# A change to a kernel

A Trainium2 kernel in Tile. Each change is traced through the code before it is run; then its result is given, and at the end why.

## The inputs

From the reference program:

~~~python
D_MODEL = 2048
BATCH = 1
SEQ = 256
DEPTH = 1
N_BRANCH = 4
BRANCH_WIDTH = D_MODEL // 4
LRU_WIDTH = BRANCH_WIDTH
LRU_BLOCKS = 8
LRU_BLOCK_DIM = LRU_WIDTH // LRU_BLOCKS
LRU_CONV = 4
LRU_C = 8.0
POOL_WIDTH = BRANCH_WIDTH
POOL_WINDOWS = (2, 4, 8, 16)
POOL_GROUPS = 4
POOL_GROUP_DIM = POOL_WIDTH // POOL_GROUPS
SCONV_WIDTH = BRANCH_WIDTH
SCONV_K = 3
ATTN_HEADS = 8
HEAD_DIM = BRANCH_WIDTH // ATTN_HEADS
ATTN_WIDTH = ATTN_HEADS * HEAD_DIM
Q_BLOCK = 128
D_FF = 4 * D_MODEL
EPS = 1e-6
IN_SIZES = (LRU_WIDTH, POOL_WIDTH, 3 * SCONV_WIDTH, 3 * ATTN_WIDTH, ATTN_HEADS, N_BRANCH * D_MODEL)
N_IN = sum(IN_SIZES)
HEAD_DIM_2 = 128
DIL_GROUPS = ((128, 1), (512, 4), (2048, 16))
HEADS_PER_DIL_GROUP = 4
N_HEADS_A = HEADS_PER_DIL_GROUP * len(DIL_GROUPS)
N_HEADS_B = 4
WIDTH_A = N_HEADS_A * HEAD_DIM_2
WIDTH_B = N_HEADS_B * HEAD_DIM_2
A_OUT = HEADS_PER_DIL_GROUP * HEAD_DIM_2
D_IN = 3 * WIDTH_A + 3 * WIDTH_B + 2 * D_MODEL
D_FF_2 = 5632
CONV_WIDTH = 3
def setup_inputs(seed=0):
    out = dict(first_inputs(seed))
    for name, value in second_inputs(seed + 1).items():
        if name != "x":
            out[name + "_2"] = value
    return out
def setup_inputs(seed=0):
    import zlib
    import numpy as np
    out = dict(_drawn_inputs(seed))
    spreads = {}
    factors = {'lru_br': 40.266, 'lru_bi': 28.859, 'q_norm_g': 4.137, 'k_norm_g': 4.253, 'conv_b_2': 8.0}
    for name, (base, spread) in spreads.items():
        noise = np.random.default_rng([zlib.crc32(name.encode()), seed]).standard_normal(out[name].shape)
        drawn = base * np.exp(spread * noise) if base else spread * noise
        out[name] = __import__('jax').numpy.asarray(drawn.astype(out[name].dtype))
    for name, factor in factors.items():
        out[name] = (out[name] * factor).astype(out[name].dtype)
    return out
~~~

## The kernel

This version passes the check below. Parts that the changes do not touch are left out, as marked.

~~~python
import math
from contextlib import ExitStack
import numpy as np
import concourse.bass as bass
import concourse.tile as tile
from concourse import mybir
from concourse._compat import with_exitstack
F32 = mybir.dt.float32
F32R = mybir.dt.float32r
AF = mybir.ActivationFunctionType
ALU = mybir.AluOpType
P = 128
SEQ = 256
D = 2048
NT = D // P
EPS = 1e-6
NEG = -1e30
FF1 = 8192
FF2 = 5632
C1 = [8] * 8
C2 = [8, 8, 8, 8, 6, 6]
HD2 = 128
SCALE2 = 1.0 / math.sqrt(HD2)
NRAW = 3
NHI = 7
NLO = 6
NGRAN = 54
WIDTH = 2
def _units(w, gk, nb):
    k, n = w.shape
    a = w.reshape(k // (gk * P), gk, P, n // (nb * P), nb * P)
    return np.ascontiguousarray(a.transpose(3, 0, 2, 1, 4)).reshape(-1, P, gk * nb * P)
def _chunk_units(w, chunks):
    outs, o = [], 0
    for c in chunks:
        outs.append(_units(w[o:o + c * P], c, 2).reshape(-1))
        o += c * P
    return np.concatenate(outs)
def _chan(v):
    return np.asarray(v).reshape(-1, P).T
VEC = {}
def _vec_layout():
    o = 0
    for name, n in (
        ("norm_mix_g", 16), ("norm_mlp_g", 16), ("lru_w", 16), ("lru_b", 4), ("lru_br", 4),
        ("lru_bi", 4), ("lru_lam", 4), ("pool_scale", 4), ("sconv_w", 12), ("q_g", 1), ("k_g", 1),
        ("forget_b", 1), ("g_mix_pre_2", 16), ("g_mix_post_2", 16), ("g_ffn_pre_2", 16),
        ("g_ffn_post_2", 16), ("conv_w_2", 264), ("conv_b_2", 88),
    ):
        VEC[name] = (o, n)
        o += n
    return o
NVEC = _vec_layout()
def _pack(inp):
    i = {k: np.asarray(v) for k, v in inp.items()}
    a = {}
    def acts(x):
        t = x.reshape(SEQ, -1).T
        return np.ascontiguousarray(t.reshape(-1, P, SEQ).transpose(1, 0, 2)).reshape(P, -1)
# ... lines 60 to 92 left out
    def head(m, h):
        return m[:, h * P:(h + 1) * P]
# ... lines 95 to 107 left out
    up = i["w_up_2"][0]
    up = np.stack([up[:, :FF2].reshape(D, 44, P), up[:, FF2:].reshape(D, 44, P)], 2).reshape(D, -1)
# ... lines 110 to 113 left out
    vec = np.zeros((P, NVEC), np.float32)
    def put(name, m):
        o, n = VEC[name]
        vec[:, o:o + n] = m
# ... lines 118 to 126 left out
    put("q_g", np.tile(i["q_norm_g"][0], 2)[:, None])
    put("k_g", np.tile(i["k_norm_g"][0], 2)[:, None])
# ... lines 129 to 160 left out
    def tri384(m):
        return np.concatenate([m[:P, :P], m[P:, :]], 1)
# ... lines 163 to 181 left out
class Group:
    def __init__(self, kind, nb, units, hl, evac, need=None, pair=False):
        self.kind, self.nb, self.units, self.hl, self.evac = kind, nb, units, hl, evac
        self.need, self.pair = need, pair
        self.nkt = sum(k for _, k in units)
class Unit:
    def __init__(self, ap, width):
        self.ap, self.width = ap, width
class Slot:
    def __init__(self, g, u, k0, nk, gk0):
        self.g, self.u, self.k0, self.nk, self.gk0 = g, u, k0, nk, gk0
        self.first = self.last = False
class Builder:
    def __init__(self, tc, ctx, a, out):
        self.tc, self.nc, self.a, self.out = tc, tc.nc, a, out
        pool = lambda name, **kw: ctx.enter_context(tc.tile_pool(name=name, **kw))
        self.cp = pool("cp", bufs=1)
        self.wp = pool("wp", bufs=1)
        self.gp = pool("gp", bufs=1)
        self.tp = pool("tp", bufs=1)
        self.pp = pool("pp", bufs=1, space=bass.MemoryType.PSUM)
        self.side, self.late = [], []
        self.n = 0
    def gran(self, shape=(P, 2, SEQ), dt=F32):
        self.n += 1
        return self.gp.tile(list(shape), dt, name=f"g{self.n}", tag="g", bufs=NGRAN)
    def tmp(self, shape=(P, 2, SEQ), dt=F32, tag="t", bufs=3):
        self.n += 1
        return self.tp.tile(list(shape), dt, name=f"t{self.n}", tag=tag, bufs=bufs)
    def small(self, n=2):
        self.n += 1
        return self.tp.tile([P, n], F32, name=f"s{self.n}", tag="s", bufs=24)
    def ps(self):
        self.n += 1
        return self.pp.tile([P, 512], F32, name=f"m{self.n}", tag="m", bufs=4)
    def load(self, src):
        t = self.gran(src.shape)
        self.nc.sync.dma_start(t, src)
        return t
    def vec(self, name, j=0):
        o, n = VEC[name]
        return self.vecs[:, o + j:o + j + 1]
# ... lines 224 to 248 left out
    def run(self, groups):
        nc = self.nc
        slots, units = self.slots(groups)
        st = {"dma": 0, "hi": 0, "lo": 0}
        def dma():
            if st["dma"] == len(units):
                return
            u = units[st["dma"]]
            st["dma"] += 1
            self.n += 1
            u.t = self.wp.tile([P, u.width], F32, name=f"wr{self.n}", tag="raw", bufs=NRAW)
            nc.sync.dma_start(u.t, u.ap)
        def hi():
            if st["hi"] == len(slots):
                return
            s = slots[st["hi"]]
            st["hi"] += 1
            w = s.g.nb * P
            s.src = s.u.t[:, s.k0 * w:(s.k0 + s.nk) * w]
            self.n += 1
            s.hi = self.wp.tile([P, s.nk * w], F32R, name=f"wh{self.n}", tag="hi", bufs=NHI)
            nc.scalar.copy(s.hi, s.src)
        def lo():
            if st["lo"] == len(slots):
                return
            s = slots[st["lo"]]
            st["lo"] += 1
            w = s.g.nb * P
            self.n += 1
            s.lo = self.wp.tile([P, s.nk * w], F32R, name=f"wl{self.n}", tag="lo", bufs=NLO)
            nc.vector.tensor_tensor(s.lo, s.src, s.hi, op=ALU.subtract)
            if s.u.last is s:
                dma()
        self.prologue(dma)
        while st["dma"] < NRAW:
            dma()
        hi()
        for i in range(NHI - 1):
            if st["hi"] < NHI - 1:
                hi()
            if st["lo"] < NLO - 1:
                lo()
            self.pump()
        ended = []
        for s in slots:
            g = s.g
            while len(g.hl) < s.gk0 + s.nk or (s.first and g.need and not g.need()):
                assert self.late or self.side
                self.pump()
            if s.first:
                self.n += 1
                g.ps = self.pp.tile([P, 2, 512], F32, name=f"mm{self.n}", tag="mm", bufs=2)
            self.matmuls(s)
            new = [e for e in (x.evac(x.ps) for x in ended) if self.step(e)]
            self.pump()
            hi()
            lo()
            self.late += [e for e in new if self.step(e)]
            ended = [g] if s.last else []
        self.late += [e.evac(e.ps) for e in ended]
        while self.late or self.side:
            self.pump()
    def matmuls(self, s):
        nc, g, hi, lo = self.nc, s.g, s.hi, s.lo
        w = g.nb * P
        for j in range(s.nk):
            kt = s.gk0 + j
            x = g.hl[kt]
            first, last = kt == 0, kt == g.nkt - 1
            if g.kind == "as":
                for t in range(2):
                    xh, xl = x[:, t * P:(t + 1) * P], x[:, SEQ + t * P:SEQ + (t + 1) * P]
                    o = g.ps[:, t, :]
                    nc.tensor.matmul(o, xh, hi[:, j * w:(j + 1) * w], start=first, stop=False)
                    nc.tensor.matmul(o, xh, lo[:, j * w:(j + 1) * w], start=False, stop=False)
                    nc.tensor.matmul(o, xl, hi[:, j * w:(j + 1) * w], start=False, stop=last)
                continue
            for b in range(g.nb):
                o = g.ps[:, b, :]
                h = hi[:, j * w + b * P:j * w + (b + 1) * P]
                l = lo[:, j * w + b * P:j * w + (b + 1) * P]
                if g.kind == "fold":
                    o = o[:, 0:SEQ]
                    nc.tensor.matmul(o, h, x[:, 0:SEQ], start=first, stop=False)
                    nc.tensor.matmul(o, h, x[:, SEQ:], start=False, stop=False)
                    nc.tensor.matmul(o, l, x[:, 0:SEQ], start=False, stop=last)
                else:
                    nc.tensor.matmul(o, h, x, start=first, stop=False)
                    nc.tensor.matmul(o[:, SEQ:], l, x[:, 0:SEQ], start=False, stop=last)
    def step(self, g):
        try:
            next(g)
            return True
        except StopIteration:
            return False
    def pump(self):
        self.late = [g for g in self.late if self.step(g)]
        head = self.side[:WIDTH]
        keep = [g for g in head if self.step(g)]
        self.side = keep + self.side[len(head):]
    def split_act(self, hl, src, scale=None):
        nc = self.nc
        if scale is None:
            nc.scalar.copy(hl[:, 0:SEQ], src)
            nc.vector.tensor_tensor(hl[:, SEQ:], src, hl[:, 0:SEQ], op=ALU.subtract)
        else:
            nc.scalar.activation(hl[:, 0:SEQ], src, AF.Copy, scale=scale)
            nc.vector.scalar_tensor_tensor(hl[:, SEQ:], src, scale, hl[:, 0:SEQ], op0=ALU.mult, op1=ALU.subtract)
    def split_to(self, lst, srcs):
        nc = self.nc
        hls = []
        for src, g in srcs:
            hl = self.hl_tile()
            if g is None:
                nc.scalar.copy(hl[:, 0:SEQ], src)
            else:
                nc.scalar.activation(hl[:, 0:SEQ], src, AF.Copy, scale=g)
            hls.append(hl)
        yield
        for (src, g), hl in zip(srcs, hls):
            if g is None:
                nc.vector.tensor_tensor(hl[:, SEQ:], src, hl[:, 0:SEQ], op=ALU.subtract)
            else:
                nc.vector.scalar_tensor_tensor(hl[:, SEQ:], src, g, hl[:, 0:SEQ], op0=ALU.mult, op1=ALU.subtract)
            lst.append(hl)
    def hl_tile(self):
        return self.gran((P, 2 * SEQ), F32R)
    def sum_ps(self, ps, dst, nb=2):
        nc = self.nc
        t = self.tmp()
        nc.scalar.copy(t[:, 0:nb], ps[:, 0:nb, SEQ:])
        yield
        nc.vector.tensor_tensor(dst, ps[:, 0:nb, 0:SEQ], t[:, 0:nb], op=ALU.add)
    def add_ps(self, ps, acc):
        nc = self.nc
        t = self.tmp()
        nc.scalar.copy(t, ps[:, :, SEQ:])
        yield
        nc.vector.tensor_tensor(acc, acc, t, op=ALU.add)
        nc.vector.tensor_tensor(acc, acc, ps[:, :, 0:SEQ], op=ALU.add)
    def sq_acc(self, st, src):
        nc = self.nc
        t = self.gran() if st.get("acc") is None else self.tmp()
        nc.scalar.activation(t, src, AF.Square)
        yield
        if st.get("acc") is None:
            st["acc"] = t
        else:
            nc.vector.tensor_tensor(st["acc"], st["acc"], t, op=ALU.add)
    def rstd(self, st):
        nc = self.nc
        acc = st["acc"]
        ps = self.ps()
        for t in range(2):
            for h in range(2):
                nc.tensor.matmul(ps[:, 2 * t:2 * t + 2], acc[:, h, t * P:(t + 1) * P], self.ones[:, 0:2],
                                 start=h == 0, stop=h == 1)
        v, y, u = self.small(), self.small(), self.small()
        nc.vector.tensor_scalar(v, ps[:, 0:4:2], 1.0 / D, EPS, op0=ALU.mult, op1=ALU.add)
        nc.scalar.activation(u, v, AF.Sqrt)
        nc.vector.reciprocal(y, u)
        self.newton(y, v, u)
        st["tok"] = y
        yield
        b = self.gran((P, 2, P))
        for t in range(2):
            nc.vector.tensor_scalar(b[:, t], self.ones, y[:, t:t + 1], None, op0=ALU.mult)
        ps2 = self.ps()
        for t in range(2):
            nc.tensor.matmul(ps2[:, t * P:(t + 1) * P], b[:, t], self.ident, start=True, stop=True)
        row = self.gran()
        nc.scalar.copy(row[:, 0], ps2[:, 0:SEQ])
        nc.scalar.copy(row[:, 1], ps2[:, 0:SEQ])
        st["row"] = row
        yield
    def newton(self, y, v, u):
        nc = self.nc
        nc.vector.tensor_tensor(u, y, y, op=ALU.mult)
        nc.vector.tensor_tensor(u, u, v, op=ALU.mult)
        nc.vector.tensor_scalar(u, u, -0.5, 1.5, op0=ALU.mult, op1=ALU.add)
        nc.vector.tensor_tensor(y, y, u, op=ALU.mult)
    def prologue(self, dma):
        nc, a = self.nc, self.a
        self.vecs = self.cp.tile([P, NVEC], F32, name="vecs")
        nc.sync.dma_start(self.vecs, a["vec"])
        x = [self.gran() for _ in range(8)]
        ax = a["x"].rearrange("p (t n s) -> p t n s", n=2, s=SEQ)
        def loadx(q):
            for t in range(2 * q, 2 * q + 2):
                nc.sync.dma_start(x[t], ax[:, t])
        loadx(0)
        dma()
        base = self.cp.tile([P, a["c_base"].shape[1]], F32, name="base")
        nc.sync.dma_start(base, a["c_base"])
        loadx(1)
        loadx(2)
        dma()
        loadx(3)
        self.ident = base[:, 0:P]
        self.ones = base[:, P:2 * P]
        self.inv = base[:, 2 * P:2 * P + 16]
        self.selw = base[:, 2 * P + 16:2 * P + 160]
        self.hmask = base[:, 2 * P + 160:2 * P + 168]
        self.st1 = {}
        def prep():
            for t in range(8):
                for j in range(2):
                    hl = self.hl_tile()
                    self.split_act(hl, x[t][:, j], self.vec("norm_mix_g", 2 * t + j))
                    self.xn1.append(hl)
                yield
            for t in range(8):
                yield from self.sq_acc(self.st1, x[t])
            yield from self.rstd(self.st1)
            x.clear()
        self.side.append(prep())
    def normed(self, st, ps, dst, nb=2):
        yield from self.sum_ps(ps, dst, nb)
        while "row" not in st:
            yield
        self.nc.vector.tensor_tensor(dst, dst, st["row"][:, 0:nb], op=ALU.mult)
    def block1(self):
        nc, a = self.nc, self.a
        G = []
        self.xn1 = xn = []
        st = None
# ... lines 475 to 477 left out
        done = {"n": 0}
        def side(gen):
            def wrapped():
                yield from gen
                done["n"] += 1
            self.side.append(wrapped())
        def proj(lst, starts):
            def evac(ps):
                t = self.gran()
                yield from self.normed(self.st1, ps, t)
                lst.append(t)
                for n, fn in starts:
                    if len(lst) == n:
                        side(fn())
            return evac
        def evac_f(ps):
            t = self.gran()
            self.selt = [self.load(a["c_selt"][:, i * 512:(i + 1) * 512]) for i in range(2)]
            self.caus = self.load(a["c_caus"])
            yield from self.normed(self.st1, ps, t[:, 0:1], 1)
            f.append(t)
            side(self.attn1(qk, f, v))
        def evac_v(ps):
            while "tok" not in self.st1:
                yield
            for t in range(2):
                o = self.gran((P, 512))
                nc.scalar.activation(o, ps[:, t], AF.Copy, scale=self.st1["tok"][:, t:t + 1])
                v.append(o)
            self.wlru = [self.load(a["w_lru"][:, i * 512:(i + 1) * 512]) for i in range(2)]
            self.wpool = self.load(a["w_pool"])
        def us(ap, per, nk):
            return [[(ap[g * per + j], nk) for j in range(per)] for g in range(ap.shape[0] // per)]
        lru = lambda: self.lru(xs)
        starts = [(2, lru)] + [(3 + g // 2, (lambda g=g: self.pool(xs, g, g + 1))) for g in (1, 3)]
        starts = [(2, lru), (3, lambda: self.pool(xs, 0)), (4, lambda: self.pool(xs, 1))]
        starts += [(7, lambda: self.sconv(xs, 0)), (10, lambda: self.sconv(xs, 1))]
        for u in us(a["w_v"], 4, 4):
            G.append(Group("as", 4, u, xn, evac_v))
        for u in us(a["w_qk"], 2, 8):
            G.append(Group("ws", 2, u, xn, proj(qk, [])))
        for u in us(a["w_f"], 1, 16):
            G.append(Group("ws", 1, u, xn, evac_f))
        for u in us(a["w_xs"], 2, 8):
            G.append(Group("ws", 2, u, xn, proj(xs, starts)))
        gate = {}
        self.merged = merged = []
        macc = {}
        def evac_gate(j, k):
            def evac(ps):
                t = self.gran()
                yield from self.normed(self.st1, ps, t)
                gate[j, k] = t
            return evac
        def evac_branch(j, k):
            def evac(ps):
                g = gate.pop((j, k))
                nc.scalar.activation(g, g, AF.Sigmoid)
                yield
                if k == 0:
                    macc[j] = self.gran()
                    nc.vector.tensor_tensor(macc[j], ps[:, :, 0:SEQ], g, op=ALU.mult)
                else:
                    nc.vector.tensor_tensor(g, ps[:, :, 0:SEQ], g, op=ALU.mult)
                    nc.vector.tensor_tensor(macc[j], macc[j], g, op=ALU.add)
                if k == 0 and j >= 6:
                    ax = a["x"].rearrange("p (t n s) -> p t n s", n=2, s=SEQ)
                    for q in range(4 * j - 24, 4 * j - 20):
                        self.x[q] = self.load(ax[:, q])
                if k == 3:
                    yield
                    m = macc.pop(j)
                    yield from self.split_to(merged, [(m[:, b], None) for b in range(2)])
            return evac
        NSIDE = 6
        gu, bu = us(a["w_gate"], 2, 8), us(a["w_branch"], 1, 4)
        AHEAD = 2
# ... lines 555 to 565 left out
        def evac_out(t):
            def evac(ps):
                yield from self.add_ps(ps, self.x[t])
                yield
                yield from self.split_to(u1, [(self.x[t][:, b], self.vec("norm_mlp_g", 2 * t + b)) for b in range(2)])
                yield from self.sq_acc(self.st2, self.x[t])
                if t == 7:
                    self.side.append(self.rstd(self.st2))
            return evac
        for t, u in enumerate(us(a["w_out"], 2, 8)):
            G.append(Group("ws", 2, u, merged, evac_out(t)))
        hid = [[] for _ in C1]
        self.st3 = {}
        self.xn2 = []
        def evac_up(c):
            def evac(ps):
                s, h = self.tmp(tag="v", bufs=4), self.tmp(tag="v", bufs=4)
                yield from self.normed(self.st2, ps, s)
                nc.vector.scalar_tensor_tensor(h, s, 0.0, s, op0=ALU.max, op1=ALU.mult)
                yield
                yield from self.split_to(hid[c], [(h[:, b], None) for b in range(2)])
            return evac
        def evac_down(c, t):
            def evac(ps):
                yield from self.add_ps(ps, self.x[t])
                if c == len(C1) - 1:
                    yield
                    yield from self.split_to(self.xn2, [(self.x[t][:, b], self.vec("g_mix_pre_2", 2 * t + b)) for b in range(2)])
                    yield from self.sq_acc(self.st3, self.x[t])
                    if t == 7:
                        self.side.append(self.rstd(self.st3))
            return evac
        up = us(a["w_up"], 2, 8)
# ... lines 599 to 606 left out
        ui = 0
# ... lines 608 to 616 left out
    def lru(self, xs):
# ... lines 618 to 631 left out
        us = []
# ... lines 633 to 685 left out
        xs[0] = xs[1] = None
    def emit_y(self, k, t, src, scale=None):
        hl = self.hl_tile()
        self.split_act(hl, src, scale)
        self.y[k][t] = hl
    def pool(self, xs, half):
        nc = self.nc
        x = xs[2 + half]
        for j in range(2):
            g = 2 * half + j
            src = x[:, j]
            s = None
            for d in range(g + 1):
                k = 1 << d
                n = self.gran((P, SEQ))
                nc.vector.tensor_tensor(n[:, k:], src[:, k:], src[:, :SEQ - k], op=ALU.add)
                nc.vector.tensor_copy(n[:, 0:k], src[:, 0:k])
                src = n
                if d % 2:
                    yield
            win = 2 << g
            pl = self.tmp((P, SEQ), tag="h", bufs=3)
            nc.vector.scalar_tensor_tensor(pl, src, 1.0 / win, x[:, j], op0=ALU.mult, op1=ALU.subtract)
            e = self.small(16)
            nc.vector.tensor_tensor(e[:, 0:win - 1], src[:, 0:win - 1], self.inv[:, 0:win - 1], op=ALU.mult)
            nc.vector.tensor_tensor(pl[:, 0:win - 1], e[:, 0:win - 1], x[:, j, 0:win - 1], op=ALU.subtract)
            yield
            ps = self.ps()
            nc.tensor.matmul(ps[:, 0:SEQ], self.wpool[:, g * P:(g + 1) * P], pl, start=True, stop=True)
            yield
            self.emit_y(1, g, ps[:, 0:SEQ], self.vec("pool_scale", g))
            yield
        xs[2 + half] = None
    def sconv(self, xs, half):
        nc = self.nc
        a, b, c = xs[4 + 3 * half], xs[5 + 3 * half], xs[6 + 3 * half]
        flat = [a[:, 0], a[:, 1], b[:, 0], b[:, 1], c[:, 0], c[:, 1]]
        for j in range(2):
            t = 2 * half + j
            gb, gc, xc = flat[3 * j:3 * j + 3]
            v = self.tmp((P, SEQ), tag="h", bufs=3)
            o = self.gran((P, SEQ))
            nc.vector.tensor_tensor(v, gc, xc, op=ALU.mult)
            nc.vector.tensor_scalar(o, v, self.vec("sconv_w", 8 + t), None, op0=ALU.mult)
            yield
            for k in (1, 2):
                nc.vector.scalar_tensor_tensor(o[:, k:], v[:, :SEQ - k], self.vec("sconv_w", (2 - k) * 4 + t),
                                               o[:, k:], op0=ALU.mult, op1=ALU.add)
            nc.vector.tensor_tensor(o, o, gb, op=ALU.mult)
            yield
            self.emit_y(2, t, o)
            yield
        for q in range(3):
            xs[4 + 3 * half + q] = None
    def attn1(self, qk, f, v):
        nc = self.nc
        H = 8
# ... lines 743 to 756 left out
        L, X = lx[:, 0], lx[:, 1]
# ... lines 758 to 761 left out
        yield
        ps = self.ps()
        for t in range(4):
            sq = self.tmp()
            nc.scalar.activation(sq, qk[t], AF.Square)
            for j in range(2):
                i = 2 * t + j
                c0 = 16 - 2 * i
                nc.tensor.matmul(ps[:, 0:SEQ], self.selw[:, c0:c0 + P], sq[:, j], start=i == 0, stop=i == 7)
            yield
        vv, r = self.gran(), self.gran()
# ... lines 773 to 791 left out
        for t in range(4):
# ... lines 793 to 795 left out
            for hh in range(2):
# ... lines 797 to 808 left out
                S = self.ps()
# ... lines 810 to 834 left out
        for i, (lo, hi) in enumerate(((0, P), (P, 384))):
# ... lines 836 to 840 left out
        for i, (lo, hi) in enumerate(((0, P), (P, 384))):
            nc.scalar.activation(e[:, lo:hi], e[:, lo:hi], AF.Exp, bias=ng[:, i:i + 1], accum_out=sm[:, i:i + 1])
        return e, sm
    def rowscale(self, e, r):
        for i, (lo, hi) in enumerate(((0, P), (P, 384))):
            self.nc.vector.tensor_scalar(e[:, lo:hi], e[:, lo:hi], r[:, i:i + 1], None, op0=ALU.mult)
    def transp(self, e):
        nc = self.nc
        ps = self.ps()
        for i in range(3):
            nc.tensor.transpose(ps[:, i * P:(i + 1) * P], e[:, i * P:(i + 1) * P], self.ident)
        yield
        pt = self.gran((P, 384))
        nc.vector.tensor_copy(pt, ps[:, 0:384])
        yield
        return pt
    def pv(self, y, v, pt, first, last):
        nc = self.nc
        nc.tensor.matmul(y[:, 0:SEQ], v[:, 0], pt[:, 0:SEQ], start=first, stop=False)
        nc.tensor.matmul(y[:, P:SEQ], v[:, 1], pt[:, SEQ:384], start=False, stop=last)
    def block2(self):
        nc, a = self.nc, self.a
        G = []
        xn, st = self.xn2, self.st3
        self.y2 = [[None] * 4, [None] * 4]
        v, cur, bms = [], [], {}
        done = {"n": 0}
        def side(gen):
            def wrapped():
                yield from gen
                done["n"] += 1
            self.side.append(wrapped())
        def us(ap, per, nk):
            return [[(ap[g * per + j], nk) for j in range(per)] for g in range(ap.shape[0] // per)]
        def evac_v(ps):
            while "tok" not in st:
                yield
            if not v:
                self.stick_c = [self.load(a["c_stick"][:, 0:512]), self.load(a["c_stick"][:, 512:640])]
            for t in range(2):
                o = self.gran((P, 512))
                nc.scalar.activation(o, ps[:, t], AF.Copy, scale=st["tok"][:, t:t + 1])
                v.append(o)
        def evac_qk(i):
            def evac(ps):
                t = self.gran()
                yield from self.normed(st, ps, t)
                cur.append(t)
                if i < 4:
                    side(self.stick(i, t, v))
                    cur.clear()
                    return
                s = (i - 4) // 3
                if len(cur) == 1:
                    bms[s] = [self.load(a["c_bm"][4 * g + s]) for g in range(3)]
                if len(cur) == 3:
                    side(self.dil(s, list(cur), v, bms.pop(s)))
                    cur.clear()
            return evac
# ... lines 900 to 910 left out
        def evac_gate(j, k):
            def evac(ps):
                t = self.gran()
                yield from self.normed(st, ps, t)
                gate[j, k] = t
            return evac
        def evac_branch(j, k):
            def evac(ps):
                g = gate.pop((j, k))
                nc.scalar.activation(g, g, AF.Sigmoid)
                yield
                if k == 0:
                    macc[j] = self.gran()
                    nc.vector.tensor_tensor(macc[j], ps[:, :, 0:SEQ], g, op=ALU.mult)
                else:
                    nc.vector.tensor_tensor(g, ps[:, :, 0:SEQ], g, op=ALU.mult)
                    m = macc.pop(j)
                    nc.vector.tensor_tensor(m, m, g, op=ALU.add)
                    yield
                    yield from self.split_to(merged, [(m[:, b], None) for b in range(2)])
            return evac
        AHEAD = 4
# ... lines 933 to 941 left out
        mix = [None] * 8
        raw = {}
        def load_p(t, lst):
            if t == 4:
                raw["p"] = self.load(a["p"].rearrange("p (n s) -> p n s", n=2))
            if t == 6:
                yield from self.split_to(lst, [(raw["p"][:, b], None) for b in range(2)])
        st4, st5, st6 = {}, {}, {}
        u2, ph = [], []
        e = [None] * 8
        def post(src, sta, gname, then):
            yield from self.rstd(sta)
            for t in range(8):
                row = sta["row"]
                nc.vector.tensor_tensor(src[t], src[t], row, op=ALU.mult)
                for b in range(2):
                    nc.vector.scalar_tensor_tensor(self.x[t][:, b], src[t][:, b], self.vec(gname, 2 * t + b),
                                                   self.x[t][:, b], op0=ALU.mult, op1=ALU.add)
                yield
                yield from then(t)
        def then_ffn(t):
            yield from self.split_to(u2, [(self.x[t][:, b], self.vec("g_ffn_pre_2", 2 * t + b)) for b in range(2)])
        def mixpost():
            yield from post(mix, st4, "g_mix_post_2", then_ffn)
            mix.clear()
            for t in range(8):
                yield from self.sq_acc(st5, self.x[t])
            yield from self.rstd(st5)
        def evac_out(t):
            def evac(ps):
                mix[t] = self.gran()
                yield from self.sum_ps(ps, mix[t])
                yield
                yield from self.sq_acc(st4, mix[t])
                yield from load_p(t, pt)
                if t == 7:
                    self.side.append(mixpost())
            return evac
        for t, u in enumerate(us(a["w2_out"], 2, 8)):
            G.append(Group("ws", 2, u, merged, evac_out(t)))
        pt, pt2 = [], []
        def evac_ple(t):
            def evac(ps):
                e[t] = self.gran()
                yield from self.sum_ps(ps, e[t])
            return evac
        pu = us(a["w2_ple"], 1, 2)
        for t in range(4):
            G.append(Group("ws", 2, pu[t], pt, evac_ple(t)))
        hid = [[] for _ in C2]
        f = [None] * 8
        def evac_up(c, i):
            def evac(ps):
                s, v2 = self.tmp(tag="v", bufs=4), self.tmp(tag="v", bufs=4)
                yield from self.normed(st5, ps, s)
                yield
                w = lambda b, k: self.vec("conv_w_2", (2 * i + b) * 3 + k)
                for b in range(2):
                    nc.scalar.activation(v2[:, b], s[:, b], AF.Identity, scale=w(b, 2),
                                         bias=self.vec("conv_b_2", 2 * i + b))
                yield
                for b in range(2):
                    for k in (1, 2):
                        nc.vector.scalar_tensor_tensor(v2[:, b, k:], s[:, b, :SEQ - k], w(b, 2 - k), v2[:, b, k:],
                                                       op0=ALU.mult, op1=ALU.add)
                gt, val = v2[:, 0], v2[:, 1]
                yield
                t = self.tmp((P, SEQ), tag="h", bufs=3)
                nc.scalar.activation(t, gt, AF.Square)
                yield
                nc.vector.tensor_scalar(t, t, 0.044715, 1.0, op0=ALU.mult, op1=ALU.add)
                nc.vector.tensor_tensor(t, t, gt, op=ALU.mult)
                nc.vector.tensor_tensor(val, val, gt, op=ALU.mult)
                yield
                nc.scalar.activation(t, t, AF.Sigmoid, scale=2.0 * math.sqrt(2.0 / math.pi))
                yield
                nc.vector.tensor_tensor(t, t, val, op=ALU.mult)
                yield
                yield from self.split_to(hid[c], [(t, None)])
            return evac
        def then_ple(t):
            yield from self.split_to(ph, [(self.x[t][:, b], None) for b in range(2)])
        def ffnpost():
            yield from post(f, st6, "g_ffn_post_2", then_ple)
            f.clear()
        def evac_down(c, t):
            def evac(ps):
                if c == 0:
                    f[t] = self.gran()
                    yield from self.sum_ps(ps, f[t])
                else:
                    yield from self.add_ps(ps, f[t])
                if c == len(C2) - 1:
                    yield
                    yield from self.sq_acc(st6, f[t])
                    yield from load_p(t, pt2)
                    if t == 7:
                        self.side.append(ffnpost())
            return evac
        up = us(a["w2_up"], 2, 8)
        downs, o = [], 0
        for c, n in enumerate(C2):
            row = []
            for t in range(8):
                el = P * n * 256
                row.append([(a["w2_down"][o:o + el].rearrange("(p e) -> p e", p=P), n)])
                o += el
            downs.append(row)
        ui = 0
        for c in range(len(C2) + 1):
            if c < len(C2):
                for _ in range(C2[c]):
                    G.append(Group("ws", 2, up[ui], u2, evac_up(c, ui)))
                    ui += 1
            if c > 0:
                for t in range(8):
                    G.append(Group("ws", 2, downs[c - 1][t], hid[c - 1], evac_down(c - 1, t)))
        for t in range(4, 8):
            G.append(Group("ws", 2, pu[t], pt2, evac_ple(t)))
        def evac_pg(t):
            def evac(ps):
                s = self.tmp(tag="v", bufs=4)
                yield from self.sum_ps(ps, s)
                nc.scalar.activation(s, s, AF.Sigmoid)
                yield
                nc.vector.tensor_tensor(s, s, e[t], op=ALU.mult)
                nc.vector.tensor_tensor(self.x[t], self.x[t], s, op=ALU.add)
                nc.sync.dma_start(self.out.rearrange("p (t n s) -> p t n s", n=2, s=SEQ)[:, t], self.x[t])
            return evac
        for t, u in enumerate(us(a["w2_pg"], 2, 8)):
            G.append(Group("ws", 2, u, ph, evac_pg(t)))
        return G
    def stick(self, h, qk, v):
        nc = self.nc
        q, k = qk[:, 0], qk[:, 1]
        mask = self.stick_c[0][:, 0:384]
        ntri = self.stick_c[0][:, 384:512]
        nones = self.stick_c[1]
        S = self.ps()
        nc.tensor.matmul(S[:, 0:SEQ], k[:, 0:P], q, start=True, stop=True)
        nc.tensor.matmul(S[:, SEQ:384], k[:, P:], q[:, P:], start=True, stop=True)
        yield
        e, z = self.gran((P, 384)), self.gran((P, 384))
        nc.scalar.activation(e, S[:, 0:384], AF.Abs, scale=SCALE2)
        nc.scalar.activation(e, e, AF.Exp, scale=-1.0)
        nc.scalar.activation(e, e, AF.Ln, bias=1.0)
        nc.vector.tensor_scalar(z, S[:, 0:384], SCALE2, None, op0=ALU.mult)
        yield
        sp = self.gran((P, 384))
        nc.vector.scalar_tensor_tensor(e, z, 0.0, e, op0=ALU.max, op1=ALU.add)
        nc.vector.tensor_tensor(sp, e, mask, op=ALU.mult)
        nc.vector.tensor_tensor(z, z, e, op=ALU.subtract)
        yield
        ps = self.ps()
        nc.tensor.matmul(ps[:, 0:SEQ], ntri, sp[:, 0:SEQ], start=True, stop=False)
        nc.tensor.matmul(ps[:, P:SEQ], nones, sp[:, SEQ:384], start=False, stop=True)
        nc.tensor.matmul(ps[:, SEQ:384], ntri, sp[:, SEQ:384], start=True, stop=True)
        yield
        nc.vector.tensor_tensor(z, z, ps[:, 0:384], op=ALU.add)
        nc.scalar.activation(z, z, AF.Exp)
        nc.vector.tensor_tensor(z, z, mask, op=ALU.mult)
        yield
        y = self.ps()
        vv = [v[0][:, h * P:(h + 1) * P], v[1][:, h * P:(h + 1) * P]]
        nc.tensor.matmul(y[:, 0:SEQ], vv[0], z[:, 0:SEQ], start=True, stop=False)
        nc.tensor.matmul(y[:, P:SEQ], vv[1], z[:, SEQ:384], start=False, stop=True)
        yield
        hl = self.hl_tile()
        self.split_act(hl, y[:, 0:SEQ])
        self.y2[1][h] = hl
    def dil(self, s, qks, v, bms):
# ... lines 1113 to 1115 left out
        for g in range(3):
            bm = bms[g]
            q, k = qks[g][:, 0], qks[g][:, 1]
            S = self.ps()
# ... lines 1120 to 1154 left out
        hl = self.hl_tile()
        self.split_act(hl, y[:, 0:SEQ])
        self.y2[0][s] = hl
@with_exitstack
def body(ctx: ExitStack, tc: tile.TileContext, a, out):
    b = Builder(tc, ctx, a, out)
    ctx.enter_context(tc.manual_schedule())
    groups = b.block1()
    groups += b.block2()
    b.run(groups)
def kernel(**inputs):
    import concourse.bacc as _bacc
    from concourse.bass_utils import run_bass_kernel_spmd as _run
    arrays = {f"in_{n}_dram": v for n, v in _pack(inputs).items()}
    nc = _bacc.Bacc("TRN2", target_bir_lowering=False, num_devices=1)
    a = {n[3:-5]: nc.dram_tensor(n, v.shape, F32, kind="ExternalInput").ap() for n, v in arrays.items()}
    out = nc.dram_tensor("out_0_dram", (P, NT * SEQ), F32, kind="ExternalOutput").ap()
    with tile.TileContext(nc) as tc:
        body(tc, a, out)
    r = _run(nc, [arrays], core_ids=[0])
    o = np.asarray(r.results[0]["out_0_dram"]).reshape(P, NT, SEQ)
    return np.ascontiguousarray(o.transpose(2, 1, 0)).reshape(1, SEQ, D)
~~~

## The check

Each version is built for the chip and then run in the instruction-level simulator with its race detector on. The run must end, and the outputs must be finite and agree with the reference within bounds. A version can fail by a data race, a semaphore race, a deadlock, NaN or inf, wrong values, a read of memory that it has not written, or a refusal by the build. The simulator fills memory that was never written with NaN and refuses most reads of bytes that still belong to an earlier tile. Tile gives a tile its slot at its first write; tiles of one tag take their slots in the order in which the code first writes them, while other ready work may be reordered; a deadlock over slots is found when the kernel is built. The race detector takes semaphore waits and drains, with what follows from them, as order. Queue order serves between TensorE's matmuls and transposes, except in the row-tile case below; on another engine it does not order a compute instruction's write after an earlier compute instruction's read, whatever the distance. It also counts as data races, when nothing orders them, two engines on one PSUM bank and 32-partition quadrant, reads included; two matmuls from different row tiles of one tiling mode into one bank and quadrant; and two Pool instructions in which different Q7 cores both read or both write the same 16 partitions, the cores being counted from each operand's start partition. A wait on an engine's compute instruction covers its earlier compute instructions. Most reads of SBUF or PSUM bytes last written under another tensor's name are refused, padding included.

## Change 1, to the kernel above

~~~diff
--- before.py
+++ after.py
@@ -24,6 +24,8 @@
 NRAW = 3
 NHI = 7
 NLO = 6
+NMM = 2
+NV = {"v": 3, "w": 2}
 NGRAN = 54
 WIDTH = 2
 def _units(w, gk, nb):
@@ -201,13 +203,22 @@
         self.tp = pool("tp", bufs=1)
         self.pp = pool("pp", bufs=1, space=bass.MemoryType.PSUM)
         self.side, self.late = [], []
+        self.open = 0
+        self.used = dict.fromkeys(NV, 0)
         self.n = 0
     def gran(self, shape=(P, 2, SEQ), dt=F32):
         self.n += 1
         return self.gp.tile(list(shape), dt, name=f"g{self.n}", tag="g", bufs=NGRAN)
-    def tmp(self, shape=(P, 2, SEQ), dt=F32, tag="t", bufs=3):
+    def tmp(self, shape=(P, 2, SEQ), dt=F32, tag="t", bufs=2):
         self.n += 1
         return self.tp.tile(list(shape), dt, name=f"t{self.n}", tag=tag, bufs=bufs)
+    def ring(self, tag):
+        while self.used[tag] == NV[tag]:
+            yield
+        self.used[tag] += 1
+        return self.tmp(tag=tag, bufs=NV[tag])
+    def drop(self, tag):
+        self.used[tag] -= 1
     def small(self, n=2):
         self.n += 1
         return self.tp.tile([P, n], F32, name=f"s{self.n}", tag="s", bufs=24)
@@ -282,22 +293,22 @@
         self.prologue(dma)
         while st["dma"] < NRAW:
             dma()
-        hi()
         for i in range(NHI - 1):
-            if st["hi"] < NHI - 1:
-                hi()
+            self.pump()
+            hi()
             if st["lo"] < NLO - 1:
                 lo()
-            self.pump()
         ended = []
         for s in slots:
             g = s.g
-            while len(g.hl) < s.gk0 + s.nk or (s.first and g.need and not g.need()):
+            while len(g.hl) < s.gk0 + s.nk or (
+                    s.first and (self.open == NMM or (g.need and not g.need()))):
                 assert self.late or self.side
                 self.pump()
             if s.first:
                 self.n += 1
-                g.ps = self.pp.tile([P, 2, 512], F32, name=f"mm{self.n}", tag="mm", bufs=2)
+                g.ps = self.pp.tile([P, 2, 512], F32, name=f"mm{self.n}", tag="mm", bufs=NMM)
+                self.open += 1
             self.matmuls(s)
             new = [e for e in (x.evac(x.ps) for x in ended) if self.step(e)]
             self.pump()
@@ -379,6 +390,7 @@
         nc.scalar.copy(t[:, 0:nb], ps[:, 0:nb, SEQ:])
         yield
         nc.vector.tensor_tensor(dst, ps[:, 0:nb, 0:SEQ], t[:, 0:nb], op=ALU.add)
+        self.open -= 1
     def add_ps(self, ps, acc):
         nc = self.nc
         t = self.tmp()
@@ -386,33 +398,42 @@
         yield
         nc.vector.tensor_tensor(acc, acc, t, op=ALU.add)
         nc.vector.tensor_tensor(acc, acc, ps[:, :, 0:SEQ], op=ALU.add)
+        self.open -= 1
     def sq_acc(self, st, src):
         nc = self.nc
-        t = self.gran() if st.get("acc") is None else self.tmp()
+        t = self.gran()
         nc.scalar.activation(t, src, AF.Square)
         yield
         if st.get("acc") is None:
             st["acc"] = t
         else:
             nc.vector.tensor_tensor(st["acc"], st["acc"], t, op=ALU.add)
-    def rstd(self, st):
-        nc = self.nc
-        acc = st["acc"]
+    def rstd(self, st, tail=None):
+        nc = self.nc
+        parts = [st["acc"]]
+        if tail is not None:
+            t = self.gran()
+            nc.scalar.activation(t, tail, AF.Square)
+            parts.append(t)
+            yield
         ps = self.ps()
         for t in range(2):
-            for h in range(2):
-                nc.tensor.matmul(ps[:, 2 * t:2 * t + 2], acc[:, h, t * P:(t + 1) * P], self.ones[:, 0:2],
-                                 start=h == 0, stop=h == 1)
+            n = 0
+            for acc in parts:
+                for h in range(2):
+                    n += 1
+                    nc.tensor.matmul(ps[:, 2 * t:2 * t + 2], acc[:, h, t * P:(t + 1) * P], self.ones[:, 0:2],
+                                     start=n == 1, stop=n == 2 * len(parts))
         v, y, u = self.small(), self.small(), self.small()
         nc.vector.tensor_scalar(v, ps[:, 0:4:2], 1.0 / D, EPS, op0=ALU.mult, op1=ALU.add)
         nc.scalar.activation(u, v, AF.Sqrt)
         nc.vector.reciprocal(y, u)
         self.newton(y, v, u)
         st["tok"] = y
-        yield
         b = self.gran((P, 2, P))
         for t in range(2):
             nc.vector.tensor_scalar(b[:, t], self.ones, y[:, t:t + 1], None, op0=ALU.mult)
+        yield
         ps2 = self.ps()
         for t in range(2):
             nc.tensor.matmul(ps2[:, t * P:(t + 1) * P], b[:, t], self.ident, start=True, stop=True)
@@ -430,20 +451,22 @@
     def prologue(self, dma):
         nc, a = self.nc, self.a
         self.vecs = self.cp.tile([P, NVEC], F32, name="vecs")
-        nc.sync.dma_start(self.vecs, a["vec"])
+        nc.sync.dma_start(self.vecs[:, 0:16], a["vec"][:, 0:16])
         x = [self.gran() for _ in range(8)]
         ax = a["x"].rearrange("p (t n s) -> p t n s", n=2, s=SEQ)
-        def loadx(q):
-            for t in range(2 * q, 2 * q + 2):
-                nc.sync.dma_start(x[t], ax[:, t])
+        def loadx(t):
+            nc.sync.dma_start(x[t], ax[:, t])
         loadx(0)
+        dma()
+        loadx(1)
+        dma()
+        nc.sync.dma_start(self.vecs[:, 16:], a["vec"][:, 16:])
+        loadx(2)
         dma()
         base = self.cp.tile([P, a["c_base"].shape[1]], F32, name="base")
         nc.sync.dma_start(base, a["c_base"])
-        loadx(1)
-        loadx(2)
-        dma()
-        loadx(3)
+        for t in range(3, 8):
+            loadx(t)
         self.ident = base[:, 0:P]
         self.ones = base[:, P:2 * P]
         self.inv = base[:, 2 * P:2 * P + 16]
@@ -504,6 +527,7 @@
                 o = self.gran((P, 512))
                 nc.scalar.activation(o, ps[:, t], AF.Copy, scale=self.st1["tok"][:, t:t + 1])
                 v.append(o)
+            self.open -= 1
             self.wlru = [self.load(a["w_lru"][:, i * 512:(i + 1) * 512]) for i in range(2)]
             self.wpool = self.load(a["w_pool"])
         def us(ap, per, nk):
@@ -512,8 +536,8 @@
         starts = [(2, lru)] + [(3 + g // 2, (lambda g=g: self.pool(xs, g, g + 1))) for g in (1, 3)]
         starts = [(2, lru), (3, lambda: self.pool(xs, 0)), (4, lambda: self.pool(xs, 1))]
         starts += [(7, lambda: self.sconv(xs, 0)), (10, lambda: self.sconv(xs, 1))]
-        for u in us(a["w_v"], 4, 4):
-            G.append(Group("as", 4, u, xn, evac_v))
+        G.append(Group("as", 4, [(a["w_v"][i, :, j * 1024:(j + 1) * 1024], 2) for i in range(4) for j in range(2)],
+                       xn, evac_v))
         for u in us(a["w_qk"], 2, 8):
             G.append(Group("ws", 2, u, xn, proj(qk, [])))
         for u in us(a["w_f"], 1, 16):
@@ -534,6 +558,7 @@
                 g = gate.pop((j, k))
                 nc.scalar.activation(g, g, AF.Sigmoid)
                 yield
+                self.open -= 1
                 if k == 0:
                     macc[j] = self.gran()
                     nc.vector.tensor_tensor(macc[j], ps[:, :, 0:SEQ], g, op=ALU.mult)
@@ -579,11 +604,14 @@
         self.xn2 = []
         def evac_up(c):
             def evac(ps):
-                s, h = self.tmp(tag="v", bufs=4), self.tmp(tag="v", bufs=4)
+                s = yield from self.ring("v")
                 yield from self.normed(self.st2, ps, s)
+                h = yield from self.ring("w")
                 nc.vector.scalar_tensor_tensor(h, s, 0.0, s, op0=ALU.max, op1=ALU.mult)
+                self.drop("v")
                 yield
                 yield from self.split_to(hid[c], [(h[:, b], None) for b in range(2)])
+                self.drop("w")
             return evac
         def evac_down(c, t):
             def evac(ps):
@@ -762,7 +790,7 @@
         yield
         ps = self.ps()
         for t in range(4):
-            sq = self.tmp()
+            sq = self.gran()
             nc.scalar.activation(sq, qk[t], AF.Square)
             for j in range(2):
                 i = 2 * t + j
@@ -881,6 +909,7 @@
                 o = self.gran((P, 512))
                 nc.scalar.activation(o, ps[:, t], AF.Copy, scale=st["tok"][:, t:t + 1])
                 v.append(o)
+            self.open -= 1
         def evac_qk(i):
             def evac(ps):
                 t = self.gran()
@@ -919,6 +948,7 @@
                 g = gate.pop((j, k))
                 nc.scalar.activation(g, g, AF.Sigmoid)
                 yield
+                self.open -= 1
                 if k == 0:
                     macc[j] = self.gran()
                     nc.vector.tensor_tensor(macc[j], ps[:, :, 0:SEQ], g, op=ALU.mult)
@@ -949,33 +979,49 @@
         st4, st5, st6 = {}, {}, {}
         u2, ph = [], []
         e = [None] * 8
-        def post(src, sta, gname, then):
-            yield from self.rstd(sta)
-            for t in range(8):
-                row = sta["row"]
-                nc.vector.tensor_tensor(src[t], src[t], row, op=ALU.mult)
-                for b in range(2):
-                    nc.vector.scalar_tensor_tensor(self.x[t][:, b], src[t][:, b], self.vec(gname, 2 * t + b),
-                                                   self.x[t][:, b], op0=ALU.mult, op1=ALU.add)
-                yield
-                yield from then(t)
-        def then_ffn(t):
-            yield from self.split_to(u2, [(self.x[t][:, b], self.vec("g_ffn_pre_2", 2 * t + b)) for b in range(2)])
+        def post(src, sta, gname, lst, gain):
+            yield from self.rstd(sta, src[7])
+            row, prev = sta["row"], None
+            for t in range(9):
+                if t < 8:
+                    x = self.x[t]
+                    nc.vector.tensor_tensor(src[t], src[t], row, op=ALU.mult)
+                    for b in range(2):
+                        nc.vector.scalar_tensor_tensor(x[:, b], src[t][:, b], self.vec(gname, 2 * t + b), x[:, b],
+                                                       op0=ALU.mult, op1=ALU.add)
+                if prev:
+                    self.step(prev)
+                if t < 8:
+                    prev = self.split_to(lst, [(x[:, b], gain and self.vec(gain, 2 * t + b)) for b in range(2)])
+                    next(prev)
+                yield
+            src.clear()
         def mixpost():
-            yield from post(mix, st4, "g_mix_post_2", then_ffn)
-            mix.clear()
-            for t in range(8):
-                yield from self.sq_acc(st5, self.x[t])
+            yield from post(mix, st4, "g_mix_post_2", u2, "g_ffn_pre_2")
+            acc = self.gran()
+            nc.scalar.activation(acc, self.x[0], AF.Square)
+            sq = []
+            for t in range(1, 8, 2):
+                yield
+                for q in sq:
+                    nc.vector.tensor_tensor(acc, acc, q, op=ALU.add)
+                sq = [self.gran() for q in self.x[t:t + 2]]
+                for q, x in zip(sq, self.x[t:t + 2]):
+                    nc.scalar.activation(q, x, AF.Square)
+            yield
+            nc.vector.tensor_tensor(acc, acc, sq[0], op=ALU.add)
+            st5["acc"] = acc
             yield from self.rstd(st5)
         def evac_out(t):
             def evac(ps):
                 mix[t] = self.gran()
                 yield from self.sum_ps(ps, mix[t])
+                if t == 7:
+                    self.side.append(mixpost())
+                    return
                 yield
                 yield from self.sq_acc(st4, mix[t])
                 yield from load_p(t, pt)
-                if t == 7:
-                    self.side.append(mixpost())
             return evac
         for t, u in enumerate(us(a["w2_out"], 2, 8)):
             G.append(Group("ws", 2, u, merged, evac_out(t)))
@@ -992,9 +1038,10 @@
         f = [None] * 8
         def evac_up(c, i):
             def evac(ps):
-                s, v2 = self.tmp(tag="v", bufs=4), self.tmp(tag="v", bufs=4)
+                s = yield from self.ring("v")
                 yield from self.normed(st5, ps, s)
                 yield
+                v2 = yield from self.ring("w")
                 w = lambda b, k: self.vec("conv_w_2", (2 * i + b) * 3 + k)
                 for b in range(2):
                     nc.scalar.activation(v2[:, b], s[:, b], AF.Identity, scale=w(b, 2),
@@ -1004,6 +1051,7 @@
                     for k in (1, 2):
                         nc.vector.scalar_tensor_tensor(v2[:, b, k:], s[:, b, :SEQ - k], w(b, 2 - k), v2[:, b, k:],
                                                        op0=ALU.mult, op1=ALU.add)
+                self.drop("v")
                 gt, val = v2[:, 0], v2[:, 1]
                 yield
                 t = self.tmp((P, SEQ), tag="h", bufs=3)
@@ -1016,14 +1064,10 @@
                 nc.scalar.activation(t, t, AF.Sigmoid, scale=2.0 * math.sqrt(2.0 / math.pi))
                 yield
                 nc.vector.tensor_tensor(t, t, val, op=ALU.mult)
+                self.drop("w")
                 yield
                 yield from self.split_to(hid[c], [(t, None)])
             return evac
-        def then_ple(t):
-            yield from self.split_to(ph, [(self.x[t][:, b], None) for b in range(2)])
-        def ffnpost():
-            yield from post(f, st6, "g_ffn_post_2", then_ple)
-            f.clear()
         def evac_down(c, t):
             def evac(ps):
                 if c == 0:
@@ -1032,11 +1076,12 @@
                 else:
                     yield from self.add_ps(ps, f[t])
                 if c == len(C2) - 1:
+                    if t == 7:
+                        self.side.append(post(f, st6, "g_ffn_post_2", ph, None))
+                        return
                     yield
                     yield from self.sq_acc(st6, f[t])
                     yield from load_p(t, pt2)
-                    if t == 7:
-                        self.side.append(ffnpost())
             return evac
         up = us(a["w2_up"], 2, 8)
         downs, o = [], 0
@@ -1051,7 +1096,7 @@
         for c in range(len(C2) + 1):
             if c < len(C2):
                 for _ in range(C2[c]):
-                    G.append(Group("ws", 2, up[ui], u2, evac_up(c, ui)))
+                    G.append(Group("ws", 2, up[ui], u2, evac_up(c, ui), pair=False))
                     ui += 1
             if c > 0:
                 for t in range(8):
@@ -1060,16 +1105,17 @@
             G.append(Group("ws", 2, pu[t], pt2, evac_ple(t)))
         def evac_pg(t):
             def evac(ps):
-                s = self.tmp(tag="v", bufs=4)
+                s = yield from self.ring("v")
                 yield from self.sum_ps(ps, s)
                 nc.scalar.activation(s, s, AF.Sigmoid)
                 yield
                 nc.vector.tensor_tensor(s, s, e[t], op=ALU.mult)
                 nc.vector.tensor_tensor(self.x[t], self.x[t], s, op=ALU.add)
+                self.drop("v")
                 nc.sync.dma_start(self.out.rearrange("p (t n s) -> p t n s", n=2, s=SEQ)[:, t], self.x[t])
             return evac
         for t, u in enumerate(us(a["w2_pg"], 2, 8)):
-            G.append(Group("ws", 2, u, ph, evac_pg(t)))
+            G.append(Group("ws", 2, u, ph, evac_pg(t), pair=False))
         return G
     def stick(self, h, qk, v):
         nc = self.nc
~~~

### Trace

1. The diff, in order.
- New constants NMM=2 and NV={"v":3,"w":2}.
- `__init__` gains `open` and `used`. Tag "t" goes from 3 to 2 buffers. `ring` and `drop` are new.
- `run`: start-up pumps before `hi()`, a new group waits while `open == NMM`, and `open += 1` follows.
- `sum_ps`/`add_ps` decrement `open`. `sq_acc` always takes a gran.
- `rstd` takes an optional tail tile, and one yield moves.
- `prologue`: `vecs` arrives in two DMAs, and x loads are reordered.
- `evac_v` and `evac_branch` (both blocks) decrement `open`. The w_v units are halved.
- The `evac_up`s and `evac_pg` use rings. attn1's `sq` becomes a gran.
- `post`, `mixpost`, `evac_out` and `evac_down` are restructured. `pair=False` equals the default.

2. Does every group return its `open` count exactly once? proj, `evac_f`, `evac_gate`, `evac_qk` and both `evac_up`s go through `normed`, hence `sum_ps`. `evac_out` of block 1 and `evac_down` use `add_ps` or `sum_ps`. `evac_ple`, `evac_pg` and block 2's `evac_out` use `sum_ps`. `evac_v` and `evac_branch` have their own line. No printed path decrements twice. In `evac_branch` the line stands before the `ps` read, but no yield separates them, so the next "mm" tile's matmuls are still written after that read.

3. Can the wait on `open == NMM` spin for ever or hit the assert? `ended` holds at most one group, and that group's evac is unstarted. With open=2 the other group is therefore in `late`. Trip at block 1's start: v opens (1), qk0 opens (2) and v's evac starts. qk1 needs v's count back, and v's evac needs "tok"; prep in `side` supplies it through `rstd`, and v drops the count. Middle trip, supposing that in block 2's up phase three evacs hold "v" after their `sum_ps` before the st5 row: their counts are returned. The fourth waits in `ring` with its count, and the fifth makes 2. The sixth pumps, which advances `mixpost` in `side`; the row arrives, and the "v" holders reach `drop`. None of these waits needs the unstarted evac. It closes for the printed generators.

4. Ring "w": in block 1 `h` is taken while "v" is held, but a "w" holder only needs `split_to` to finish. In block 2 "w" is dropped after the last read of `val`; "v" is dropped after the last read of `s`. In `evac_pg` the drop follows the last read of `s`. A new tile in either ring is thus first written after the earlier tile's last access has been emitted.

5. Tag "h", 3 buffers: `t` outlives `drop("w")` by the copy and the subtract, two steps. A successor obtaining "w" at the drop needs two steps before its own Square writes `t`, and it stands later in `late`. So at most the old tile, the second "w" holder's and at most one more are live: three fit.

6. Tag "t" falls to 2. In `sum_ps` and `add_ps` the tile lives from the copy to the add, and that interval lies inside an open count, which is at most 2. `sq_acc` and attn1's `sq`, the other printed users, moved to grans. Left-out lines in lru, attn1 and dil may use "t"; they are not judged here.

7. Do the halved w_v units match? The old unit is 4 k-tiles × 512 = 2048 columns laid out k-major; slices of 1024 hold 2 k-tiles each. 4×2 units × 2 gives nkt=16. Slot cutting is left out; with 1024-wide slots each unit has one slot. Start-up issues 3 units; trips 0 to 4 do one hi and one lo each, and each lo issues a DMA, so 8 units are issued and hi reaches slot 5. In the main loop hi takes the remaining w_v slots n+6 with 8+n issued, so `s.u.t` exists. DMA k+3 is written after lo of unit k's last slot, so the raw ring of 3 never waits on a later reader. hi stands at 6 of 7 and lo at 5 of 6 on entry, as the old bounds gave.

8. Prologue: `vec("norm_mix_g")` uses columns 0 to 15, covered by the first DMA; the others come from the second, emitted before any pump. `base` is loaded in the same function, before prep is queued. Exactly three `dma()` calls are made, equal to NRAW.

9. `rstd`: with tail, n runs 1 to 4 per t, start at 1, stop at 4; without it, 1 to 2. The t=1 start clears bits of the bank after group t=0 is complete, so no partial sum is lost. The Trainium skill's PSUM page says such a start clears bits, not data, so columns 0:2 keep their sum. `b` is now written before the yield and read by the matmul after it.

10. Is st4["acc"] complete before `rstd` uses it? evac_out(6) runs step 1 and step 2 in one trip, Square at step 3, add at step 4. Even with one slot per group, `late` is pumped before `side`, so step 4 precedes the first step of `mixpost`, whose matmuls come a yield later. The same holds for f and st6. Tile 7 enters once, as tail: `return` skips its `sq_acc`. `load_p` acts only on t=4 and 6, so skipping it at 7 loses nothing.

11. `post`: t=0 to 7 scales, updates x and starts `split_to`. The previous pair is finished one trip later, and trip 8 finishes the eighth, so the lists reach 16 in order. `gain and ...` gives None for ph, handled by `split_to`. Tail Square reads src[7] before its scaling. `src.clear()` comes after all uses.

12. `mixpost` squares: x0, then pairs 1-2, 3-4, 5-6, then `self.x[7:9]` with one tile; adds cover seven, the last being `sq[0]`. Slicing needs `self.x` to be a list; its creation is left out.

13. Granules: in the block 2 up/down phase u2 16, x 8, f 8, e 4, row 1 and two hid chunks of 8 make 53 of 54, and no new gran falls there. The st6 squares come once u2 is dead. The `mixpost` squares come before f and hid fill. During w2_out merged 16, mix 8, x 8, p and pt 3, acc and a few squares remain below 54. The attn1 phase gains one `sq`; its total cannot be formed from the printed lines.

14. SBUF: "t" loses one 2 KiB tile and "v"+"w" gain one, so the net is nil. PSUM stays at 4 + 2×2 banks.

15. No fault was found. The riskiest new access is reuse of "t" with two buffers, closed by the `open == NMM` gate with the decrement after the read. The residual risk is slot pressure in left-out attn1, lru and dil lines. The forecast is a pass.

Verdict before the run: it passes the check (chance of passing: 81 in 100).

### Result

The version passed the check.

## Why change 1 passed

A near version deadlocked:

~~~text
DeadlockException: Deadlock detected!
Tile t3111_19175 (needed by I-19176, InstActivation from kernel.py::1025) is waiting for a slot of tag 'w' of pool 'tp' (bufs=2); all of that tag's slots are held by t3107_19149, t3110_19172.
Tile wr3125_19249 (needed by I-19250, InstDMACopy from kernel.py::260) is waiting for a slot of tag 'raw' of pool 'wp' (bufs=3); all of that tag's slots are held by wr3091_19056, wr3106_19127, wr3114_19186.
If the tiles on a line above must be live at the same time, raise bufs= for their tag or give some of them another tag.
  line 1193, in kernel: with tile.TileContext(nc) as tc:
~~~

From that version to this one (the hunks that bear on the fault; 7 others are left out):

~~~diff
--- before.py
+++ after.py
@@ -25,4 +25,6 @@
 NHI = 7
 NLO = 6
+NMM = 2
+NV = {"v": 3, "w": 2}
 NGRAN = 54
 WIDTH = 2
@@ -202,4 +204,6 @@
         self.pp = pool("pp", bufs=1, space=bass.MemoryType.PSUM)
         self.side, self.late = [], []
+        self.open = 0
+        self.used = dict.fromkeys(NV, 0)
         self.n = 0
     def gran(self, shape=(P, 2, SEQ), dt=F32):
@@ -209,4 +213,11 @@
         self.n += 1
         return self.tp.tile(list(shape), dt, name=f"t{self.n}", tag=tag, bufs=bufs)
+    def ring(self, tag):
+        while self.used[tag] == NV[tag]:
+            yield
+        self.used[tag] += 1
+        return self.tmp(tag=tag, bufs=NV[tag])
+    def drop(self, tag):
+        self.used[tag] -= 1
     def small(self, n=2):
         self.n += 1
@@ -291,10 +302,12 @@
         for s in slots:
             g = s.g
-            while len(g.hl) < s.gk0 + s.nk or (s.first and g.need and not g.need()):
+            while len(g.hl) < s.gk0 + s.nk or (
+                    s.first and (self.open == NMM or (g.need and not g.need()))):
                 assert self.late or self.side
                 self.pump()
             if s.first:
                 self.n += 1
-                g.ps = self.pp.tile([P, 2, 512], F32, name=f"mm{self.n}", tag="mm", bufs=2)
+                g.ps = self.pp.tile([P, 2, 512], F32, name=f"mm{self.n}", tag="mm", bufs=NMM)
+                self.open += 1
             self.matmuls(s)
             new = [e for e in (x.evac(x.ps) for x in ended) if self.step(e)]
@@ -378,4 +391,5 @@
         yield
         nc.vector.tensor_tensor(dst, ps[:, 0:nb, 0:SEQ], t[:, 0:nb], op=ALU.add)
+        self.open -= 1
     def add_ps(self, ps, acc):
         nc = self.nc
@@ -385,4 +399,5 @@
         nc.vector.tensor_tensor(acc, acc, t, op=ALU.add)
         nc.vector.tensor_tensor(acc, acc, ps[:, :, 0:SEQ], op=ALU.add)
+        self.open -= 1
     def sq_acc(self, st, src):
         nc = self.nc
@@ -588,9 +605,12 @@
         def evac_up(c):
             def evac(ps):
-                s, h = self.tmp(tag="v", bufs=3), self.tmp(tag="w", bufs=2)
+                s = yield from self.ring("v")
                 yield from self.normed(self.st2, ps, s)
+                h = yield from self.ring("w")
                 nc.vector.scalar_tensor_tensor(h, s, 0.0, s, op0=ALU.max, op1=ALU.mult)
+                self.drop("v")
                 yield
                 yield from self.split_to(hid[c], [(h[:, b], None) for b in range(2)])
+                self.drop("w")
             return evac
         def evac_down(c, t):
@@ -1017,8 +1039,8 @@
         def evac_up(c, i):
             def evac(ps):
-                s = self.tmp(tag="v", bufs=3)
+                s = yield from self.ring("v")
                 yield from self.normed(st5, ps, s)
                 yield
-                v2 = self.tmp(tag="w", bufs=2)
+                v2 = yield from self.ring("w")
                 w = lambda b, k: self.vec("conv_w_2", (2 * i + b) * 3 + k)
                 for b in range(2):
@@ -1030,4 +1052,5 @@
                         nc.vector.scalar_tensor_tensor(v2[:, b, k:], s[:, b, :SEQ - k], w(b, 2 - k), v2[:, b, k:],
                                                        op0=ALU.mult, op1=ALU.add)
+                self.drop("v")
                 gt, val = v2[:, 0], v2[:, 1]
                 yield
@@ -1042,4 +1065,5 @@
                 yield
                 nc.vector.tensor_tensor(t, t, val, op=ALU.mult)
+                self.drop("w")
                 yield
                 yield from self.split_to(hid[c], [(t, None)])
~~~

The place most likely to break is the slot rings "v" and "w" of the `evac_up` generators, several of which can start before the normalising row exists. The rule comes from the checker's statement: tiles of one tag are first written in code order, and a slot cycle is found at build.

In the near version `v2 = self.tmp(tag="w", bufs=2)` was taken without asking whether an earlier "w" tile had had its last access emitted. Its message shows that: t3111_19175 waits for a "w" slot held by t3107_19149 and t3110_19172, at an activation, while a "raw" tile, wr3125_19249, waits as well. Likely the holders' remaining accesses stood later in an engine's order than the blocked activation; the message does not name that pair.

Here `while self.used[tag] == NV[tag]: yield` keeps a third "w" tile from being written, and `self.drop("w")` follows the last emitted access: `nc.vector.tensor_tensor(t, t, val, op=ALU.mult)` in block 2, `split_to` in block 1. So a successor's write always comes after the holder's accesses in code order. Evacuations now held in `ring("v")` keep their PSUM tile (those held in `ring("w")` have already returned their count in `sum_ps`), so `self.open == NMM` holds back a new group's matmuls until a count is returned. The near version lacked both gates. Which of them alone would suffice was not run.

On a chip. No chip run of this version is shown, and a pass in the simulator leaves that open.

The trace in hindsight. The forecast was right. Steps 3 and 4 decided it: the open count and the drops after last access.

Step 10 holds: the printed `run` takes steps 1 and 2 of an evacuation in one trip, and even with one slot per group the add for tile 6 is emitted before the first step of `mixpost`. Step 13's "53 of 54" adds up, since 16+8+8+4+1+16 make 53, and the change puts no new gran into that phase; that unlisted tiles such as `stick_c` and `v` are released by then was not traced. Step 7's one slot per unit rests on left-out lines, as does step 12's list `self.x`.

The pass settles slot pressure in attn1, lru and dil for tags "t" and "g", as far as the build goes.

To carry over. When evacuation generators share a small tag, check that each new tile's first write is emitted after the last access of the tile whose slot it takes, and that a generator kept waiting also holds back the PSUM tiles behind it.
